# A change to a kernel

A Trainium2 kernel in raw Bass. Each change is traced through the code before it is run; then its result is given, and at the end why.

## The inputs

From the reference program:

~~~python
D_MODEL = 1024
BATCH = 1
SEQ = 256
DEPTH = 1
DEC_BATCH = 8
DEC_SEQ = 4
PAST_LEN = 2048
PAGE_SIZE = 128
HEAD_DIM = 64
N_ATT_HEADS = 12
ATT_WIDTH = N_ATT_HEADS * HEAD_DIM
CONV_GROUPS = 4
CONV_WIDTH = D_MODEL - ATT_WIDTH
CONV_K = 3
DILATION_PATTERNS = ((128, 1), (512, 4), (2048, 16))
WINDOW_MAX = max(w for w, _ in DILATION_PATTERNS)
Q_BLOCK = 128
ROPE_THETA = 10000.0
N_EXPERTS = 32
TOP_K = 4
D_FF = D_MODEL
SWIGLU_ALPHA = 1.702
SWIGLU_LIMIT = 7.0
MOE_BLOCK = 128
NORM_EPS = 1e-6
NEG_INF = -1e30
IN_PROJ_WIDTH = 3 * ATT_WIDTH + 3 * CONV_WIDTH
IN_SPLITS = (ATT_WIDTH, 2 * ATT_WIDTH, 3 * ATT_WIDTH,
             3 * ATT_WIDTH + CONV_WIDTH, 3 * ATT_WIDTH + 2 * CONV_WIDTH)
kernel_name = 'hybrid_dilated_attn_shortconv_moe_step'
_drawn_inputs = setup_inputs
def setup_inputs(seed: int = 0) -> dict:
    key = jax.random.key(seed)
    ks = jax.random.split(key, 32)
    f32 = jnp.float32
    wbuf = min(WINDOW_MAX, PAST_LEN)
    def nrm(k, shape, scale=1.0):
        return jax.random.normal(k, shape, f32) * scale
    L = DEPTH
    return {
        'x_prompt': nrm(ks[0], (BATCH, SEQ, D_MODEL)),
        'x_sample': nrm(ks[1], (DEC_BATCH, DEC_SEQ, D_MODEL)),
        'cache_k': nrm(ks[2], (L, DEC_BATCH, wbuf, N_ATT_HEADS, HEAD_DIM)),
        'cache_v': nrm(ks[3], (L, DEC_BATCH, wbuf, N_ATT_HEADS, HEAD_DIM)),
        'state_conv': nrm(ks[4], (L, DEC_BATCH, CONV_K - 1, CONV_WIDTH)),
        'c_prompt': nrm(ks[5], (BATCH, D_MODEL)),
        'c_sample': nrm(ks[6], (DEC_BATCH, D_MODEL)),
        'w_ada': nrm(ks[7], (L, D_MODEL, 6 * D_MODEL), D_MODEL ** -0.5),
        'b_ada': nrm(ks[8], (L, 6 * D_MODEL), 0.02),
        'g_norm_mix': 1.0 + nrm(ks[9], (L, D_MODEL), 0.02),
        'w_in': nrm(ks[10], (L, D_MODEL, IN_PROJ_WIDTH), D_MODEL ** -0.5),
        'conv_w': nrm(ks[11], (L, CONV_K, CONV_WIDTH), CONV_K ** -0.5),
        'g_attn_out': 1.0 + nrm(ks[12], (L, ATT_WIDTH), 0.02),
        'g_conv_out': 1.0 + nrm(ks[13], (L, CONV_WIDTH), 0.02),
        'w_out': nrm(ks[14], (L, D_MODEL, D_MODEL), D_MODEL ** -0.5),
        'g_norm_ffn': 1.0 + nrm(ks[15], (L, D_MODEL), 0.02),
        'w_router': nrm(ks[16], (L, D_MODEL, N_EXPERTS), D_MODEL ** -0.5),
        'b_router': nrm(ks[17], (L, N_EXPERTS), 0.01),
        'w_gate': nrm(ks[18], (L, N_EXPERTS, D_MODEL, D_FF), D_MODEL ** -0.5),
        'b_gate': nrm(ks[19], (L, N_EXPERTS, D_FF), 0.01),
        'w_up': nrm(ks[20], (L, N_EXPERTS, D_MODEL, D_FF), D_MODEL ** -0.5),
        'b_up': nrm(ks[21], (L, N_EXPERTS, D_FF), 0.01),
        'w_down': nrm(ks[22], (L, N_EXPERTS, D_FF, D_MODEL), D_FF ** -0.5),
        'b_down': nrm(ks[23], (L, N_EXPERTS, D_MODEL), 0.01),
        'g_final': 1.0 + nrm(ks[24], (D_MODEL,), 0.02),
    }
def setup_inputs(seed=0):
    import zlib
    import numpy as np
    out = dict(_drawn_inputs(seed))
    spreads = {}
    factors = {'g_conv_out': 3.043,
     'b_router': 4.713,
     'b_gate': 21.771,
     'b_up': 27.427,
     'b_down': 25.168,
     'g_final': 8.153,
     'g_attn_out': 3.022}
    for name, (base, spread) in spreads.items():
        noise = np.random.default_rng([zlib.crc32(name.encode()), seed]).standard_normal(out[name].shape)
        drawn = base * np.exp(spread * noise) if base else spread * noise
        out[name] = __import__('jax').numpy.asarray(drawn.astype(out[name].dtype))
    for name, factor in factors.items():
        out[name] = (out[name] * factor).astype(out[name].dtype)
    return out
~~~

## The kernel

This version passes the check below. Parts that the changes do not touch are left out, as marked.

~~~python
import math
from contextlib import ExitStack
import concourse.bass as bass
from concourse import mybir
F32 = mybir.dt.float32
I32 = mybir.dt.int32
U32 = mybir.dt.uint32
ALU = mybir.AluOpType
ACT = mybir.ActivationFunctionType
AX = mybir.AxisListType
ds = bass.ds
P = 128
D = 1024
KD = D // P
SEQ = 256
NSEQ = 8
TS = 4
NSAMP = NSEQ * TS
NT = SEQ + NSAMP
HEADS = 12
HD = 64
PAIRS = HEADS // 2
ATT = HEADS * HD
CONV = D - ATT
KA, KC = ATT // P, CONV // P
NIN = 3 * ATT + 3 * CONV
# ... lines 27 to 30 left out
NEG = -1e30
LIMIT = 7.0
ALPHA = 1.702
SCALE = HD ** -0.5
RECENT = 4
# ... lines 36 to 43 stand in the diff
IN_PIECES = NIN // 256
OUT_PIECES = D // 256
FRONT_PIECES = ADA_PIECES + IN_PIECES + OUT_PIECES
EXP_PIECES = 12
EARLY = 8
# ... lines 49 to 55 left out
def program(nc, x_prompt, x_sample, cache_k, cache_v, state_conv, c_prompt, c_sample,
# ... lines 57 to 61 left out
    with ctx:
        def sb(name, shape, dt=F32):
            return ctx.enter_context(nc.sbuf_tensor(name, shape, dt))
        def sem(name):
            return ctx.enter_context(nc.semaphore(name))
        ring = sb("ring", [P, SLOTS, PIECE])
        xT = sb("xT", [P, KD, NT])
        hT = sb("hT", [P, KD, NT])
        NA = (2 * CHUNKS * ATT) + 3 * 3 * ATT + KD * NT
        arena = sb("arena", [P, NA])
        def view(off, *shape):
            n = math.prod(shape)
            a = arena[:, off:off + n]
            if len(shape) == 2:
                a = a.rearrange("p (a b) -> p a b", b=shape[1])
            if len(shape) == 3:
                a = a.rearrange("p (a b c) -> p a b c", b=shape[1], c=shape[2])
            return a
        o_k, o_v = 0, CHUNKS * ATT
        o_z = 2 * CHUNKS * ATT
        o_s = o_z + 9 * ATT
        K = view(o_k, CHUNKS, ATT)
        V = view(o_v, CHUNKS, ATT)
        Z = view(o_z, 3, 3 * ATT)
        scratch = view(o_s, KD, NT)
        xtok = view(o_z, 3, D)
        crow = view(o_z + 3 * D, D)
        csig = view(o_v, D)
        vrows = view(o_z + 4 * D, P)
        srows = view(o_z + 4 * D + P, CONV)
        rstd = view(o_k, NT)
        rstd_c = view(o_k + NT, NT)
        rope1 = view(o_v, ATT)
        rope2 = view(o_v + ATT, ATT)
        BCU = view(o_s, 3 * KC, NT)
        CES = view(o_s + 3 * KC * NT, KC, NSEQ * 6)
        NCS = 2 + 2 * NSEQ
        CO = view(o_s + 3 * KC * NT + KC * NSEQ * 6, KC, NCS)
        COT = view(o_s + 3 * KC * NT + KC * NSEQ * 6 + KC * NCS, CONV)
# ... lines 101 to 108 stand in the diff
        ye = view(o, 3, D)
        brow = [view(o + D * b, D) for b in range(3)]
        o += 3 * D
        gate_rows, up_rows = view(o, D), view(o + D, D)
        o_y = o; o += 2 * D
# ... lines 114 to 143 left out
        xe = view(o_s, KD * NT)
        actT = hT[:, :, :].rearrange("p k n -> p (k n)")
        ytok = view(0, 3, D)
        ident = sb("ident", [P, P])
        ones = sb("ones", [P, P])
        vec = sb("vec", [P, 86])
        mods = sb("mods", [P, 48, 9])
        gs1 = sb("gs1", [P, KD, 9])
        gs2 = sb("gs2", [P, KD, 9])
# ... lines 153 to 163 stand in the diff
        ps = ctx.enter_context(nc.psum_tensor("ps", [P, 8, 512], F32))
        g_mix, g_ffn, g_fin = vec[:, 48:56], vec[:, 56:64], vec[:, 64:72]
        g_cat = vec[:, 72:80]
        taps = vec[:, 80:86]
        piece_in = [sem(f"piece_in{s}") for s in range(SLOTS)]
        pieces_used = sem("pieces_used")
        pe_passed = sem("pe_passed")
        in_rows = sem("in_rows")
        in_x = sem("in_x")
        in_tab = sem("in_tab")
        in_moe = sem("in_moe")
        k_in = [sem(f"k_in{c}") for c in range(CHUNKS)]
        v_in = sem("v_in")
        k_used = sem("k_used")
        v_used = sem("v_used")
        out_kv = sem("out_kv")
        out_end = sem("out_end")
        dve_step = sem("dve_step")
        (vec_T, vec_copied, x_T, x_copied, silu, c_T, c_copied, c_sig,
         ones_set, x_sq, cat_sq, x1_sq, x2_sq, x_ss, att_ss, conv_ss,
         x1_ss, x2_ss, x_std, att_std, conv_std, x1_std, x2_std, h_ready,
         rope_done, qk_samp_T, q_blocks_set, qk_T, qk_copied, conv_rows_T, conv_rows, conv_last,
# ... lines 186 to 189 left out
         bcu_made, bcu_copied, k_stored, conv_stored) = (sem(n) for n in (
            "vec_T", "vec_copied", "x_T", "x_copied", "silu", "c_T", "c_copied", "c_sig",
            "ones_set", "x_sq", "cat_sq", "x1_sq", "x2_sq", "x_ss", "att_ss", "conv_ss",
            "x1_ss", "x2_ss", "x_std", "att_std", "conv_std", "x1_std", "x2_std", "h_ready",
            "rope_done", "qk_samp_T", "q_blocks_set", "qk_T", "qk_copied", "conv_rows_T", "conv_rows", "conv_last",
            "conv_done", "p_scores_made", "p_masked", "p_max", "p_exped", "p_normed", "p_T", "p_T_copied",
            "p_out_made", "p_out_copied", "cat_ready", "x1_ready", "mix_made", "bias_T", "bias_copied", "h2_ready",
            "logits_made", "h2_T", "h2_copied", "selected", "places_made", "gates_T", "acc0_made", "counts_ready",
# ... lines 198 to 208 stand in the diff
        hot_T_made, hot_T_ready = sem("hot_T_made"), sem("hot_T_ready")
        gate_made, up_made, gate_copied, up_copied, gate_T, up_T = (sem(n) for n in (
            "gate_made", "up_made", "gate_copied", "up_copied", "gate_T", "up_T"))
        g_biased, g_clipped, g_sig, u_biased, u_clipped, glu, act_ready = (sem(n) for n in (
            "g_biased", "g_clipped", "g_sig", "u_biased", "u_clipped", "glu", "act_ready"))
        down_made, ye_ready = sem("down_made"), sem("ye_ready")
        comb_made, acc_ready = sem("comb_made"), sem("acc_ready")
        moe_zeros = sem("moe_zeros")
        counts = {}
        def step(ins, signal, by=1):
            ins.then_inc(signal, by)
            counts[signal.name] = counts.get(signal.name, 0) + by
            return counts[signal.name]
# ... lines 222 to 246 left out
        def bank_pair(b, w):
            return ps[:, b:b + 2, :].rearrange("p b c -> p (b c)")[:, 0:w]
        @block.sync
        def _(sp):
            for row, src in ((0, b_ada), (48, g_norm_mix), (56, g_norm_ffn), (64, g_final),
                             (72, g_attn_out), (78, g_conv_out), (80, conv_w)):
                flat = src if len(src.shape) == 1 else src.rearrange(
                    "a b -> (a b)" if len(src.shape) == 2 else "a b c -> (a b c)") \
                    if len(src.shape) < 4 else src
                n = flat.shape[0] // P
                sp.dma_start(vrows[row:row + n, :], flat.rearrange("(r c) -> r c", c=P)).then_inc(in_rows, 16)
            sp.dma_start(crow[0:1, :], c_prompt).then_inc(in_rows, 16)
            sp.dma_start(crow[1:9, :], c_sample).then_inc(in_rows, 16)
            sp.dma_start(srows[0:2 * NSEQ, :], state_conv.rearrange("l b j c -> (l b j) c")).then_inc(in_rows, 16)
            sp.dma_start(ident[:, :], c_ident).then_inc(in_rows, 16)
            sp.dma_start(xtok[:, 0:2, :], x_prompt.rearrange("b (t p) d -> p (b t) d", p=P)).then_inc(in_x, 16)
            sp.dma_start(xtok[0:NSAMP, 2, :], x_sample.rearrange("b t d -> (b t) d")).then_inc(in_x, 16)
            for dst, src in ((rope[:, :, :, :], c_rope), (lcp[:, :], c_lcp), (lcs[:, :], c_lcs), (lcn[:, :, :], c_lcn)):
                sp.dma_start(dst, src).then_inc(in_tab, 16)
            def col_piece(n, w, c):
                sp.dma_start(slot_w(n), w[:, c * 256:(c + 1) * 256].rearrange("(k p) c -> p k c", p=P)) \
                    .then_inc(piece_in[n % SLOTS], 16)
            def free(n):
                if n >= SLOTS:
# ... lines 271 to 278 stand in the diff
                    sp.wait_ge(v_used, s)
                for c in range(CHUNKS):
                    sp.dma_start(V[:, c, :], key_rows(cache_v, s, c)).then_inc(v_in, 16)
            def key_rows(cache, s, c):
                a = cache[0, ds(s, 1), :, :, :].rearrange("o r h e -> (o r) (h e)")
                if c < RECENT:
                    return a[PAST - 512 + c * P:PAST - 512 + (c + 1) * P, :]
                g0 = (c - RECENT) * 32
# ... lines 287 to 293 left out
            sp.wait_ge(h_ready, 1)
            load_k(0)
            sp.wait_ge(rope_done, 6)
# ... lines 297 to 300 left out
            def expert_piece(e, j):
                if isinstance(e, int):
                    sp.wait_ge(pieces_used, FRONT_PIECES - SLOTS + 1 + j)
                else:
                    sp.wait_ge((gate_made, up_made, down_made)[j // 4], UNITS * e)
                r = (j % 4) * 256
                src = (w_gate, w_up, w_down)[j // 4][0, ds(e, 1), r:r + 256, :]
# ... lines 308 to 316 left out
            with sp.Fori(1, NEXP) as e:
# ... lines 318 to 320 left out
        def _(pool):
            pool.wait_ge(rope_done, 6)
            pool.wait_ge(z_copied, 27)
            zk, zv = Z[:, :, ATT:2 * ATT], Z[:, :, 2 * ATT:3 * ATT]
            pool.dma_start(k_prompt.rearrange("l b (t p) h e -> p (l b t) (h e)", p=P), zk[:, 0:2, :]).then_inc(k_stored, 16)
            pool.dma_start(k_sample.rearrange("l b t h e -> (l b t) (h e)"), zk[0:NSAMP, 2, :]).then_inc(k_stored, 16)
            pool.dma_start(v_prompt.rearrange("l b (t p) h e -> p (l b t) (h e)", p=P), zv[:, 0:2, :]).then_inc(out_kv, 16)
            pool.dma_start(v_sample.rearrange("l b t h e -> (l b t) (h e)"), zv[0:NSAMP, 2, :]).then_inc(out_kv, 16)
            pool.wait_ge(conv_rows, 1)
            pool.dma_start(conv_prompt.rearrange("l b j c -> (l b j) c"), COT[0:2, :]).then_inc(conv_stored, 16)
            pool.dma_start(conv_sample.rearrange("l b j c -> (l b j) c"), COT[2:NCS, :]).then_inc(conv_stored, 16)
# ... lines 332 to 338 stand in the diff
                             (brrow[0:1, :], b_router), (iota, c_iota), (tri, c_tri)):
                pool.dma_start(dst, src).then_inc(in_moe, 16)
            for t, (t0, tn) in enumerate(TOK_TILES):
                pool.wait_ge(y_copied, 2 * (t) + 2)
                dst = y_prompt[0, t0:t0 + P, :] if t < 2 else y_sample.rearrange("b t d -> (b t) d")
                pool.dma_start(dst, ytok[0:tn, t, :]).then_inc(out_end, 16)
            pool.wait_ge(out_end, 16 * 3)
        @block.tensor
        def _(te):
            tr = te.transpose
            def take_wait():
                te.sem_inc(pe_passed, 1)
            def mm(out, a, b, first, last):
                return te.matmul(out, a, b, start=first, stop=last)
# ... lines 353 to 416 left out
            for hp in range(PAIRS):
                b = 7 if hp % 2 == 0 else 0
                if hp == 1:
                    te.wait_ge(q_blocks_set, 1)
                if hp >= 2:
                    te.wait_ge(qk_copied, hp - 2 + 1)
                for i in range(4):
                    src = Z[:, i % 2, (i // 2) * ATT + hp * P:(i // 2) * ATT + (hp + 1) * P]
# ... lines 425 to 427 left out
            te.wait_ge(qk_copied, PAIRS - 1 + 1)
# ... lines 429 to 431 left out
            def p_scores(h):
                hp, a = h // 2, HD * (h % 2)
# ... lines 434 to 443 left out
            for h in range(HEADS):
                if h + 1 < HEADS:
                    p_scores(h + 1)
                hp, a = h // 2, HD * (h % 2)
# ... lines 448 to 450 left out
                for i in range(3):
                    last = tr(ps[:, 3 + h % 2, i * P:(i + 1) * P], pP[h % 2][:, i * P:(i + 1) * P], ident[:, :])
                step(last, p_T)
# ... lines 454 to 457 left out
                v0 = 2 * ATT + h * HD
                mm(ps[a:a + HD, ob, 0:P], Z[:, 0, v0:v0 + HD], pPT[h % 2][:, 0:P], True, True)
                for i in range(2):
                    last = mm(ps[a:a + HD, ob, P:2 * P], Z[:, i, v0:v0 + HD],
# ... lines 462 to 537 stand in the diff
            te.wait_ge(cat_ready, KD)
            for c in range(KD):
                n = ADA_PIECES + IN_PIECES + c // 2
                arrived(te, n)
# ... lines 542 to 545 left out
                for k in range(KD):
                    last = mm(ps[:, b, 0:NT], w[:, k, (c % 2) * P:(c % 2 + 1) * P], hT[:, k, :], k == 0, k == KD - 1)
                last.then_inc(pieces_used if c % 2 else mix_made, 1)
            te.wait_ge(in_moe, 16 * 7)
            for j in range(2):
                for k in range(KD):
                    last = tr(ps[:, 0, j * 256 + k * 32:j * 256 + (k + 1) * 32], brow[j][0:NEXP, k * P:(k + 1) * P],
# ... lines 553 to 605 left out
            def tokens_by_weights(e, x, pieces, b, m, wait_pieces, made, by, wait_x=None):
                w = KD * m
                for k in range(KD):
# ... lines 609 to 614 left out
                    for half in range(parts(m)):
                        wc = min(w, 512)
                        for q in range(P // m):
                            c0 = q * w + half * 512
# ... lines 619 to 679 left out
            def expert(e, first, last):
                n = count(e)
                by_width(te, n, lambda N: gate_up(e, N))
                if not last:
                    n1 = count(e + 1)
                    if not first:
                        te.wait_ge(hot_T_ready, UNITS * e)
                        take_wait()
                    by_width(te, n1, lambda N: gather(e + 1, N))
                by_width(te, n, lambda N: rows_T(e, N, len(slot_tiles(N)) - 1))
                if not last:
                    te.wait_ge(xe_ready, KD * e + 2 * KD)
                    take_wait()
                if not first:
# ... lines 694 to 696 left out
                    take_wait()
# ... lines 698 to 706 left out
            for t, (t0, tn) in enumerate(TOK_TILES):
                for j in range(2):
                    for k in range(4):
                        last = tr(ps[0:tn, 1 + 2 * t + j, k * P:(k + 1) * P], hT[:, 4 * j + k, t0:t0 + tn], ident[:, :])
                    step(last, y_T)
        @block.vector
        def _(ve):
            def go(ins, signal=dve_step):
                ve.wait_ge(signal, step(ins, signal))
            def TT(out, a, b, op):
# ... lines 717 to 723 stand in the diff
            go(ve.tensor_copy(cst[:, :], ps[:, 0, 96:128]), vec_copied)
            ve.wait_ge(c_sig, 1)
            go(TT(crow[0:9, :], crow[0:9, :], csig[0:9, :], ALU.mult), silu)
            ve.wait_ge(c_T, 1)
            go(ve.tensor_copy(cT[:, :, :], ps[:, 1, 0:128].rearrange("p (k c) -> p k c", c=16)[:, :, 0:9]), c_copied)
            def recip(r, std):
                ve.wait_ge(std, 1)
                go(ve.reciprocal(r, r))
# ... lines 732 to 735 left out
            go(TT(hT[:, :, :], xT[:, :, :], bc_k(rstd), ALU.mult))
# ... lines 737 to 746 left out
            def modulate(gs, f, name):
# ... lines 748 to 750 left out
                go(TT(samp(hT), samp(hT), per_seq(gs[:, :, 1:9]), ALU.mult))
                go(TT(samp(hT), samp(hT), per_seq(mods[:, f:f + 8, 1:9]), ALU.add), name)
            modulate(gs1, 0, h_ready)
            ve.wait_ge(in_tab, 16 * 4)
            for part in range(2):
                ve.wait_ge(z_copied, 3 * (3 * part + 2) + 3)
                for t, (t0, tn) in enumerate(TOK_TILES):
                    x = Z[0:tn, t, part * ATT:(part + 1) * ATT].rearrange("p (h e) -> p h e", e=HD)
                    r1 = rope1[0:tn, :].rearrange("p (h e) -> p h e", e=HD)
                    r2 = rope2[0:tn, :].rearrange("p (h e) -> p h e", e=HD)
                    H = HD // 2
                    def table(i, e0, n):
                        return rope[0:tn, t, i, e0:e0 + n].unsqueeze(1).to_broadcast([tn, HEADS, n])
                    go(TT(r1, x, table(0, 0, HD), ALU.mult))
                    go(TT(r2[:, :, 0:H], x[:, :, H:HD], table(1, 0, H), ALU.mult))
# ... lines 766 to 774 stand in the diff
            go(TT(ces[:, :, :, 2:6], samp(BCU[:, 2:4, :]), samp(BCU[:, 4:6, :]), ALU.mult))
            go(TT(BCU[:, 4:6, 0:SEQ], BCU[:, 2:4, 0:SEQ], BCU[:, 4:6, 0:SEQ], ALU.mult))
            go(ve.tensor_copy(CO[:, :, 0:2], BCU[:, 4:6, SEQ - 2:SEQ]))
            go(ve.tensor_copy(CO[:, :, 2:NCS].rearrange("p c (s j) -> p c s j", j=2), ces[:, :, :, 4:6]), conv_last)
            for c in range(KC):
                w = [taps[:, KC * j + c:KC * j + c + 1] for j in range(3)]
                y, cu = hT[:, KA + c, 0:SEQ], BCU[:, 4 + c, 0:SEQ]
                go(ve.tensor_scalar(y, cu, w[2], None, ALU.mult))
                for j in (1, 0):
                    d = 2 - j
                    go(ve.scalar_tensor_tensor(y[:, d:SEQ], cu[:, 0:SEQ - d], w[j], y[:, d:SEQ], ALU.mult, ALU.add))
                y = hT[:, KA + c, SEQ:NT].rearrange("p (s t) -> p s t", t=TS)
                go(ve.tensor_scalar(y, ces[:, c, :, 2:6], w[2], None, ALU.mult))
                for j in (1, 0):
                    go(ve.scalar_tensor_tensor(y, ces[:, c, :, j:j + 4], w[j], y, ALU.mult, ALU.add))
            go(TT(hT[:, KA:KD, :], hT[:, KA:KD, :], BCU[:, 0:2, :], ALU.mult), conv_done)
            blocks = ((0, 128), (128, 256))
            def p_mask(h):
# ... lines 793 to 796 left out
                go(ve.scalar_tensor_tensor(b, ps[:, 1 + h % 2, 0:384], SCALE, lcp[:, :], ALU.mult, ALU.add), p_masked)
                for i, (c0, cn) in enumerate(blocks):
                    go(ve.tensor_reduce(stat[:, 4 * (h % 2) + i:4 * (h % 2) + i + 1], b[:, c0:c0 + cn], AX.X, ALU.max,
                                        negate=True), p_max)
            def p_norm(h):
                b, s = pP[h % 2], stat[:, 4 * (h % 2) + 2:4 * (h % 2) + 4]
                ve.wait_ge(p_exped, 2 * (h) + 2)
                go(ve.reciprocal(s, s))
                for i, (c0, cn) in enumerate(blocks):
                    go(ve.tensor_scalar(b[:, c0:c0 + cn], b[:, c0:c0 + cn], s[:, i:i + 1], None, ALU.mult), p_normed)
            p_mask(0)
            for h in range(HEADS):
                if h + 1 < HEADS:
# ... lines 810 to 854 stand in the diff
            recip(rstd_c, conv_std)
            for k in range(KD):
                go(ve.scalar_tensor_tensor(hT[:, k, :], hT[:, k, :], g_cat[:, k:k + 1],
                                           rstd if k < KA else rstd_c, ALU.mult, ALU.mult), cat_ready)
            def residual(k, src, f, name):
                go(ve.scalar_tensor_tensor(xT[:, k, 0:SEQ], src[:, 0:SEQ], mods[:, f + k, 0:1], xT[:, k, 0:SEQ],
                                           ALU.mult, ALU.add))
                t = tmp32
                go(TT(t.rearrange("p (s t) -> p s t", t=TS), src[:, SEQ:NT].rearrange("p (s t) -> p s t", t=TS),
                      mods[:, f + k, 1:9].unsqueeze(2).to_broadcast([P, NSEQ, TS]), ALU.mult))
                go(TT(xT[:, k, SEQ:NT], xT[:, k, SEQ:NT], t, ALU.add), name)
            tmp32 = gs1[:, 0:4, :].rearrange("p a b -> p (a b)")[:, 0:NSAMP]
# ... lines 867 to 916 left out
            def one_hot_gated(e, N):
                for i, (s0, m) in enumerate(slot_tiles(N)):
# ... lines 919 to 927 left out
                    TT(hg, hg, one(G, e).to_broadcast([P, 3, P]), ALU.mult).then_inc(onehot_g, unit(N))
            def copy_up(e, N, i):
                m = slot_tiles(N)[i][1]
                ve.wait_ge(up_made, UNITS * e + unit(N) * (i + 1))
                ve.tensor_copy(up_rows[:, 0:KD * m], bank_pair(2, KD * m)).then_inc(up_copied, unit(N))
            def swiglu(e, N, i):
# ... lines 934 to 939 left out
                def bias(t, p):
                    t = one(t[:, 4 * p:4 * p + 4, :] if nq == 1 else t, e)
                    return t.rearrange("p (q c) o -> p c q o", q=nq).to_broadcast([P, w // P, nq, m])
                for p in range(parts(m)):
# ... lines 944 to 947 left out
                    TT(r(tg[:, 0:w]), r(ps[:, p, 0:w]), bias(bgT, p), ALU.add).then_inc(g_biased, by)
# ... lines 949 to 951 left out
                    TT(r(tu[:, 0:w]), r(ps[:, 2 + p, 0:w]), bias(buT, p), ALU.add).then_inc(u_biased, by)
# ... lines 953 to 955 left out
                    TT(sg[:, 0:w], sg[:, 0:w], tg[:, 0:w], ALU.mult).then_inc(glu, by)
# ... lines 957 to 992 left out
        def _(se):
            def go(ins, signal):
                se.wait_ge(signal, step(ins, signal))
            def copy(out, in_, signal):
                return step(se.copy(out, in_), signal)
# ... lines 998 to 1027 left out
            for hp in range(PAIRS):
                se.wait_ge(qk_T, hp + 1)
                b = 7 if hp % 2 == 0 else 0
                dst = Z[:, 0:2, :].rearrange("p t (i c) -> p i t c", i=3)[:, 0:2, :, hp * P:(hp + 1) * P]
                copy(dst, ps[:, b, :].rearrange("p (i t c) -> p i t c", i=2, t=2), qk_copied)
            se.wait_ge(conv_rows_T, 1)
            copy(COT[0:NCS, :], ps[0:NCS, 0, 0:CONV], conv_rows)
            blocks = ((0, 128), (128, 256))
            def p_exp(h):
                b = pP[h % 2]
                se.wait_ge(p_max, 2 * (h) + 2)
                for i, (c0, cn) in enumerate(blocks):
                    s = 4 * (h % 2)
                    step(se.activation(b[:, c0:c0 + cn], b[:, c0:c0 + cn], ACT.Exp, bias=stat[:, s + i:s + i + 1],
                                          accum_out=stat[:, s + 2 + i:s + 3 + i]), p_exped)
            p_exp(0)
            for h in range(HEADS):
                if h + 1 < HEADS:
                    p_exp(h + 1)
                hp, a = h // 2, HD * (h % 2)
                se.wait_ge(p_T, h + 1)
# ... lines 1049 to 1086 stand in the diff
            se.wait_ge(x1_ready, KD - 1 + 1)
            squares(xT, x1_sq)
            std(rstd2, 1, D, x1_ss, x1_std)
            se.wait_ge(moe_zeros, 1)
            for i in range(6):
# ... lines 1092 to 1094 left out
                copy(h2tok[0:tn, t, j * 512:(j + 1) * 512], ps[0:tn, 3 + i % 4, :], h2_copied)
            for t, (t0, tn) in enumerate(TOK_TILES):
                se.wait_ge(gates_less_max, t + 1)
                step(se.activation(gates[0:tn, t, :], gates[0:tn, t, :], ACT.Exp, accum_out=gsum[0:tn, t:t + 1]), gates_exp)
            se.wait_ge(places_made, 1)
            copy(GT[0:NEXP, :], ps[0:NEXP, 1, 0:NT], gates_T)
# ... lines 1101 to 1107 left out
            def copy_x(e, N):
                n = gather_width(N)
                per = 512 // n
                for g in range(0, KD, per):
                    se.wait_ge(gathered, KD * e + g + per)
                    se.copy(xe[:, g * n:(g + per) * n], ps[:, 6 + (g // per) % 2, 0:per * n]).then_inc(xe_ready, per)
            def copy_gate(e, N, i):
                m = slot_tiles(N)[i][1]
                se.wait_ge(gate_made, UNITS * e + unit(N) * (i + 1))
                se.copy(gate_rows[:, 0:KD * m], bank_pair(0, KD * m)).then_inc(gate_copied, unit(N))
# ... lines 1118 to 1124 left out
            def copy_hot(e, N):
                for i, (s0, m) in enumerate(slot_tiles(N)):
                    se.wait_ge(hot_T_made, UNITS * e + unit(N) * (i + 1))
                    for q in range(P // m):
                        r = slice(q * m, (q + 1) * m)
                        se.copy(bd_tile(m, i)[r, q, :], ps[r, 6 + i % 2, 0:NT]).then_inc(hot_T_ready, unit(N) * m // P)
            def copy_y(e, N):
                for i, (s0, m) in enumerate(slot_tiles(N)):
                    se.wait_ge(down_made, UNITS * e + unit(N) * (i + 1))
                    se.copy(ye[:, i, 0:KD * m], bank_pair(4, KD * m)).then_inc(ye_ready, unit(N))
# ... lines 1135 to 1164 left out
def constants():
    import numpy as np
    def log_count(dist):
        n = sum(((dist >= 0) & (dist <= w) & (dist % d == 0)).astype(np.int64) for w, d in ((128, 1), (512, 4), (2048, 16)))
        return np.where(n > 0, np.log(np.maximum(n, 1)), NEG).astype(np.float32)
    out = {"c_ident": np.eye(P, dtype=np.float32),
           "c_tri": np.triu(np.ones((P, P), np.float32), 1),
           "c_iota": np.broadcast_to(np.arange(NT, dtype=np.float32), (P, NT))}
    half = HD // 2
    inv = np.float32(10000.0) ** (-np.arange(half, dtype=np.float32) / np.float32(half))
    rope = np.zeros((P, 3, 2, HD), np.float32)
    for t in range(3):
        pos = P * t + np.arange(P) if t < 2 else PAST + np.arange(P) % TS
        ang = pos.astype(np.float32)[:, None] * inv[None, :]
        cos, sin = np.cos(ang), np.sin(ang)
        rope[:, t, 0] = np.concatenate([cos, cos], 1)
        rope[:, t, 1] = np.concatenate([-sin, sin], 1)
# ... lines 1182 to 1193 stand in the diff
    return out
def kernel(**inputs):
    import numpy as np
    import concourse.bacc as bacc
    from concourse.bass_utils import run_bass_kernel_spmd
    nc = bacc.Bacc("TRN2", target_bir_lowering=False, num_devices=1)
    arrays, args = {}, []
    for name, a in [(n, inputs[n]) for n in _INS] + list(constants().items()):
        a = np.ascontiguousarray(a)
# ... lines 1203 to 1209 left out
~~~

## The check

Each version is built for the chip and then run in the instruction-level simulator with its race detector on. The run must end, and the outputs must be finite and agree with the reference within bounds. A version can fail by a data race, a semaphore race, a deadlock, NaN or inf, wrong values, a read of memory that it has not written, or a refusal by the build. The simulator fills memory that was never written with NaN and refuses most reads of bytes that still belong to an earlier tile.

## Change 1, to the kernel above

~~~diff
--- before.py
+++ after.py
@@ -36,8 +36,10 @@
 CHUNKS = RECENT + (PAST - 512) // 16 * 4 // P
 KEYS = CHUNKS * P
 NEWCHUNK = CHUNKS
-ROWS = HEADS * TS
-COLS = PAIRS * 8
+SETS = 4
+HPS = HEADS // SETS
+QR = HPS * TS
+HALF_D = CHUNKS - 2
 SLOTS = 12
 PIECE = KD * 256
 ADA_PIECES = 6 * D // 256
@@ -101,8 +103,11 @@
         pP = [view(o_s + 384 * b, 384) for b in range(2)]
         pPT = [view(o_s + 768 + 384 * b, 384) for b in range(2)]
         KT = [view(o_s + ATT * b, PAIRS, P) for b in range(2)]
-        ST = view(o_s + 2 * ATT, CHUNKS + 1, COLS)
         sP = view(o_z + 2 * 3 * ATT, KEYS + NSAMP)
+        PT = view(o_z, CHUNKS + 1, P)
+        qb = view(o_z + (CHUNKS + 1) * P, 8, 32)
+        o_sb = view(o_z + (CHUNKS + 1) * P + 256, HPS * HD)
+        qb_all = view(o_z + 3 * ATT, NSEQ, 8 * QR)
         o = 0
         h2tok = view(o, 3, D); o += 3 * D
         acc = view(o, KD, NT); o += KD * NT
@@ -153,11 +158,10 @@
         cT = sb("cT", [P, KD, 9])
         rope = sb("rope", [P, 3, 2, HD])
         lcp = sb("lcp", [P, 384])
-        lcs = sb("lcs", [ROWS, KEYS])
-        lcn = sb("lcn", [ROWS, NSEQ, NSAMP])
-        qblk = sb("qblk", [P, PAIRS, NSEQ, 8])
+        lcs = sb("lcs", [P, KEYS])
+        lcn = sb("lcn", [P, NSEQ, NSAMP])
+        qTs = sb("qTs", [P, PAIRS, NSAMP])
         kTs = sb("kTs", [P, PAIRS, NSAMP])
-        PT = sb("PT", [P, CHUNKS + 1, COLS])
         cst = sb("cst", [P, 2 * NSEQ * KC])
         stat = sb("stat", [P, 16])
         eps = sb("eps", [P, 1])
@@ -198,11 +202,10 @@
             "gates_less_max", "gates_exp", "x2_ready", "y_ready", "y_T", "y_copied", "z_made", "z_copied",
             "bcu_made", "bcu_copied", "k_stored", "conv_stored"))
         kt_copied_a, kt_copied_d = sem("kt_copied_a"), sem("kt_copied_d")
-        st_made, st_copied = sem("st_made"), sem("st_copied")
-        s_made, s_masked, s_neg, s_exp, s_sum, s_ready = (sem(n) for n in (
-            "s_made", "s_masked", "s_neg", "s_exp", "s_sum", "s_ready"))
-        pt_made, pt_copied, o_copied = (sem(n) for n in (
-            "pt_made", "pt_copied", "o_copied"))
+        st_made, qb_zero, qb_made, qb_ready, s_made, s_masked, s_neg, s_exp, s_recip = (sem(n) for n in (
+            "st_made", "qb_zero", "qb_made", "qb_ready", "s_made", "s_masked", "s_neg", "s_exp", "s_recip"))
+        pt_made, pt_copied, o_scaled, o_T, o_copied = (sem(n) for n in (
+            "pt_made", "pt_copied", "o_scaled", "o_T", "o_copied"))
         onehot, onehot_g = sem("onehot"), sem("onehot_g")
         hot_copies = sem("hot_copies")
         gathered, xe_ready = sem("gathered"), sem("xe_ready")
@@ -271,8 +274,8 @@
                     sp.wait_ge(pieces_used, n - SLOTS + 1)
             def load_k(s):
                 for c in range(CHUNKS):
-                    if (not isinstance(s, int) or s > 0) and c < RECENT:
-                        sp.wait_ge(k_used, (s - 1) * CHUNKS + (c + 1 if c < RECENT - 1 else CHUNKS))
+                    if not isinstance(s, int) or s > 0:
+                        sp.wait_ge(k_used, (s - 1) * CHUNKS + c + 1)
                     sp.dma_start(K[:, c, :], key_rows(cache_k, s, c)).then_inc(k_in[c], 16)
             def load_v(s):
                 if not isinstance(s, int) or s > 0:
@@ -332,7 +335,7 @@
             pool.wait_ge(k_stored, 16 * 2)
             pool.wait_ge(out_kv, 16 * 2)
             pool.wait_ge(conv_stored, 16 * 2)
-            pool.wait_ge(o_copied, 2 * NSEQ)
+            pool.wait_ge(o_copied, 2 * HPS * NSEQ)
             for dst, src in ((brow[0][0:NEXP, :], b_gate[0]), (brow[1][0:NEXP, :], b_up[0]),
                              (brow[2][0:NEXP, :], b_down[0]),
                              (wr, w_router[0].rearrange("(k p) e -> p k e", p=P)),
@@ -462,76 +465,93 @@
                               pPT[h % 2][:, (1 + i) * P:(2 + i) * P], i == 0, i == 1)
                 step(last, p_out_made)
             te.wait_ge(p_out_copied, HEADS)
-            te.wait_ge(conv_rows, 1)
-            te.wait_ge(q_blocks_set, 1)
             def keys_T(s, c):
                 te.wait_ge(k_in[c], 16 * (s + 1))
-                n = CHUNKS * s + c
-                if not isinstance(s, int) or n >= 2:
-                    te.wait_ge(kt_copied_a, n - 1)
-                    te.wait_ge(kt_copied_d, n - 1)
-                b = 2 * KB(c)
+                if c >= 2:
+                    te.wait_ge(kt_copied_a, CHUNKS * s + c - 1)
+                    if c >= 4:
+                        te.wait_ge(kt_copied_d, HALF_D * s + c - 3)
+                elif not isinstance(s, int) or s > 0:
+                    te.wait_ge(kt_copied_a, CHUNKS * s)
+                    te.wait_ge(kt_copied_d, HALF_D * s)
+                b = 2 * (c % 2)
                 for hp in range(PAIRS):
                     last = tr(ps[:, b + hp // 4, (hp % 4) * P:(hp % 4 + 1) * P], K[:, c, hp * P:(hp + 1) * P], ident[:, :])
                 last.then_inc(k_used, 1)
-            def KB(c):
-                return c % 2
-            def q_blocks(s, hp):
-                if isinstance(s, int):
-                    return qblk[:, hp, s, :]
-                return qblk[:, hp, ds(s, 1), :].rearrange("p o c -> p (o c)")
-            def front(s):
+            def scores_of(out, keys):
+                for o in range(2):
+                    for j in range(SETS):
+                        half, jp = divmod(j, 2)
+                        last = mm(out(j), qb[:, 2 * j + o, :], keys(3 * half + jp + o), o == 0, o == 1)
+                return last
+            def scores(s, c):
+                te.wait_ge(kt_copied_a, CHUNKS * s + c + 1)
+                if c >= 2:
+                    te.wait_ge(kt_copied_d, HALF_D * s + c - 1)
+                if c == 0:
+                    te.wait_ge(qb_ready, s + 1)
+                    if not isinstance(s, int) or s > 0:
+                        te.wait_ge(s_masked, 3 * s)
+                    take_wait()
+                b, c0 = 5 + c // 4, (c % 4) * P
+                scores_of(lambda j: ps[32 * j:32 * j + 32, b, c0:c0 + P],
+                          lambda hp: KT[c % 2][:, hp, :]).then_inc(st_made, 1)
+            def scores_new():
+                scores_of(lambda j: ps[32 * j:32 * j + 32, 6, 384:384 + NSAMP],
+                          lambda hp: kTs[:, hp, :]).then_inc(s_made, 1)
+            def probs_T(s):
+                te.wait_ge(s_exp, s + 1)
                 if not isinstance(s, int) or s > 0:
-                    te.wait_ge(st_copied, 2 * s)
-                    te.wait_ge(kt_copied_a, CHUNKS * s)
-                    te.wait_ge(kt_copied_d, CHUNKS * s)
-                for c in range(CHUNKS + 1):
-                    if c < CHUNKS:
-                        keys_T(s, c)
+                    te.wait_ge(o_copied, 2 * HPS * s)
+                take_wait()
+                for c in range(CHUNKS):
+                    tr(ps[:, 4 + 3 * (c // 4), (c % 4) * P:(c % 4 + 1) * P], sP[:, c * P:(c + 1) * P], ident[:, :])
+                tr(ps[0:NSAMP, 7, 384:512], sP[:, KEYS:KEYS + NSAMP], ident[:, :]).then_inc(pt_made, 1)
+            def values(s):
+                te.wait_ge(v_in, 16 * CHUNKS * (s + 1))
+                te.wait_ge(pt_copied, 3 * s + 3)
+                take_wait()
+                w = HPS * HD
+                for c in range(CHUNKS):
+                    for j in range(SETS):
+                        mm(ps[32 * j:32 * j + 32, 4, 0:w], PT[:, c, 32 * j:32 * j + 32],
+                           V[:, c, w * j:w * j + w], c == 0, False)
+                for j in range(SETS):
+                    last = mm(ps[32 * j:32 * j + 32, 4, 0:w], PT[0:NSAMP, CHUNKS, 32 * j:32 * j + 32],
+                              Z[0:NSAMP, 2, 2 * ATT + w * j:2 * ATT + w * j + w], False, True)
+                last.then_inc(v_used, 1)
+            def outputs_T(s):
+                te.wait_ge(o_scaled, s + 1)
+                take_wait()
+                for i in range(HPS):
+                    for a in range(2):
+                        last = mm(ps[a * HD:(a + 1) * HD, 7, i * P:(i + 1) * P], o_sb[:, i * HD:(i + 1) * HD],
+                                  ident[:, :], True, True)
+                last.then_inc(o_T, 1)
+            for c in range(CHUNKS):
+                keys_T(0, c)
+                if c >= 1:
+                    scores(0, c - 1)
+            scores(0, CHUNKS - 1)
+            scores_new()
+            def sequence(s):
+                for c in range(CHUNKS):
+                    keys_T(s + 1, c)
                     if c >= 1:
-                        n = CHUNKS * s + c
-                        te.wait_ge(kt_copied_a, n)
-                        te.wait_ge(kt_copied_d, n)
-                        for hp in range(PAIRS):
-                            last = mm(ps[:, 4, (c - 1) * COLS + 8 * hp:(c - 1) * COLS + 8 * hp + 8],
-                                      KT[KB(c - 1)][:, hp, :], q_blocks(s, hp), True, True)
-                        last.then_inc(st_made, 1)
-                for hp in range(PAIRS):
-                    last = mm(ps[0:NSAMP, 4, CHUNKS * COLS + 8 * hp:CHUNKS * COLS + 8 * hp + 8],
-                              kTs[:, hp, :], q_blocks(s, hp), True, True)
-                last.then_inc(st_made, 1)
-                te.wait_ge(st_copied, 2 * s + 2)
-                if not isinstance(s, int) or s > 0:
-                    te.wait_ge(s_masked, 3 * s)
-                    take_wait()
-                for c in range(CHUNKS):
-                    tr(ps[0:ROWS, 5 + c // 4, (c % 4) * P:(c % 4 + 1) * P], ST[:, c, :], ident[:, :])
-                tr(ps[0:ROWS, 6, 384:416], ST[0:NSAMP, CHUNKS, :], ident[0:NSAMP, 0:NSAMP]).then_inc(s_made, 1)
-            def back(s):
-                te.wait_ge(s_ready, s + 1)
-                if not isinstance(s, int) or s > 0:
-                    te.wait_ge(o_copied, 2 * s)
-                    take_wait()
-                for c in range(CHUNKS):
-                    tr(ps[:, 7, c * COLS:(c + 1) * COLS], sP[0:ROWS, c * P:(c + 1) * P], ident[0:ROWS, 0:ROWS])
-                tr(ps[0:NSAMP, 7, CHUNKS * COLS:(CHUNKS + 1) * COLS], sP[0:ROWS, KEYS:KEYS + NSAMP],
-                   ident[0:ROWS, 0:ROWS]).then_inc(pt_made, 1)
-                te.wait_ge(v_in, 16 * CHUNKS * (s + 1))
-                te.wait_ge(pt_copied, 2 * s + 2)
-                for hp in range(PAIRS):
-                    out = ps[:, 7, 384 + 8 * hp:384 + 8 * hp + 8]
-                    for c in range(CHUNKS):
-                        mm(out, V[:, c, hp * P:(hp + 1) * P], PT[:, c, 8 * hp:8 * hp + 8], c == 0, False)
-                    last = mm(out, Z[0:NSAMP, 2, 2 * ATT + hp * P:2 * ATT + (hp + 1) * P],
-                              PT[0:NSAMP, CHUNKS, 8 * hp:8 * hp + 8], False, True)
-                last.then_inc(v_used, 1)
-            front(0)
-            front(1)
-            back(0)
+                        scores(s + 1, c - 1)
+                    if c == 3:
+                        probs_T(s)
+                    if c == 4:
+                        values(s)
+                scores(s + 1, CHUNKS - 1)
+                scores_new()
+                outputs_T(s)
+            sequence(0)
             with te.Fori(1, NSEQ - 1) as s:
-                front(s + 1)
-                back(s)
-            back(NSEQ - 1)
+                sequence(s)
+            probs_T(NSEQ - 1)
+            values(NSEQ - 1)
+            outputs_T(NSEQ - 1)
             te.wait_ge(cat_sq, KD // 2)
             sumsq(scratch, range(KA), 0, att_ss)
             sumsq(scratch, range(KA, KD), 1, conv_ss)
@@ -717,7 +737,6 @@
                 return ve.tensor_tensor(out, a, b, op)
             go(ve.memset(ones[:, :], 1.0))
             go(ve.memset(eps[:, :], EPS), ones_set)
-            go(ve.memset(qblk[:, :, :, :], 0.0))
             ve.wait_ge(vec_T, 1)
             go(ve.tensor_copy(vec[:, :], ps[:, 0, 0:86]))
             ces = CES.rearrange("p c (s j) -> p c s j", j=6)
@@ -766,9 +785,7 @@
                     go(TT(r2[:, :, H:HD], x[:, :, 0:H], table(1, H, H), ALU.mult))
                     go(TT(x, r1, r2, ALU.add), rope_done)
             ve.wait_ge(qk_samp_T, 1)
-            q6 = ps[:, 0, 0:192].rearrange("p (h s t) -> p h s t", h=PAIRS, t=TS)
-            go(ve.tensor_copy(qblk[0:HD, :, :, 0:TS], q6[0:HD]))
-            go(ve.tensor_copy(qblk[HD:P, :, :, TS:2 * TS], q6[HD:P]))
+            go(ve.tensor_copy(qTs[:, :, :], ps[:, 0, 0:192].rearrange("p (h n) -> p h n", h=PAIRS)))
             go(ve.tensor_copy(kTs[:, :, :], ps[:, 0, 192:384].rearrange("p (h n) -> p h n", h=PAIRS)), q_blocks_set)
             ve.wait_ge(bcu_copied, 6)
             go(ve.tensor_copy(ces[:, :, :, 0:2], cst[:, :].rearrange("p (c s j) -> p c s j", c=KC, j=2)))
@@ -810,45 +827,63 @@
                     p_mask(h + 1)
                 p_norm(h)
             ve.wait_ge(p_out_made, HEADS - 1 + 1)
-            def v_front(s):
-                for c in range(CHUNKS):
-                    ve.wait_ge(k_used, CHUNKS * s + c + 1)
-                    if not isinstance(s, int) or CHUNKS * s + c >= 2:
-                        ve.wait_ge(st_made, st_before(s, c))
-                    ve.tensor_copy(KT[c % 2][:, 4:6, :], ps[:, 2 * (c % 2) + 1, 0:256].rearrange("p (h n) -> p h n", h=2)) \
-                        .then_inc(kt_copied_d, 1)
+            go(ve.memset(qb, 0.0), qb_zero)
+            go(ve.memset(qb_all, 0.0), qb_zero)
+            blocks_all = qb_all.rearrange("p s (b j o r) -> p s b (j o) r", b=2, j=2, o=2)
+            for jp in range(2):
+                for i in range(HPS):
+                    lp, a = divmod(3 * jp + i, 2)
+                    r = slice(a * HD, (a + 1) * HD)
+                    q = qTs[r, :, :].rearrange("p (b k) (s t) -> p b k s t", b=2, t=TS)[:, :, lp, :, :]
+                    step(ve.tensor_copy(blocks_all[r, :, :, 2 * jp + lp - jp, TS * i:TS * i + TS],
+                                        q.rearrange("p b s t -> p s b t")), qb_made)
+            def v_keys(s, c):
+                ve.wait_ge(k_used, CHUNKS * s + c + 1)
+                ve.tensor_copy(KT[c % 2][:, 0:4, :], ps[:, 2 * (c % 2), :].rearrange("p (h n) -> p h n", h=4)) \
+                    .then_inc(kt_copied_d, 1)
+            def v_mask(s):
                 ve.wait_ge(s_made, s + 1)
                 if not isinstance(s, int) or s > 0:
                     ve.wait_ge(pt_made, s)
-                n = s if isinstance(s, int) else ds(s, 1)
                 new = lcn[:, s, :] if isinstance(s, int) else lcn[:, ds(s, 1), :].rearrange("p o n -> p (o n)")
-                for dst, src, tab in ((sP[0:ROWS, 0:512], ps[0:ROWS, 5, :], lcs[:, 0:512]),
-                                      (sP[0:ROWS, 512:KEYS], ps[0:ROWS, 6, 0:KEYS - 512], lcs[:, 512:KEYS]),
-                                      (sP[0:ROWS, KEYS:KEYS + NSAMP], ps[0:ROWS, 6, 384:416], new)):
+                for dst, src, tab in ((sP[:, 0:512], ps[:, 5, :], lcs[:, 0:512]),
+                                      (sP[:, 512:KEYS], ps[:, 6, 0:KEYS - 512], lcs[:, 512:KEYS]),
+                                      (sP[:, KEYS:KEYS + NSAMP], ps[:, 6, 384:416], new)):
                     ve.scalar_tensor_tensor(dst, src, SCALE, tab, ALU.mult, ALU.add).then_inc(s_masked, 1)
                 ve.wait_ge(s_masked, 3 * s + 3)
-                ve.tensor_reduce(stat[0:ROWS, 8:9], sP[0:ROWS, :], AX.X, ALU.max, negate=True).then_inc(s_neg, 1)
-            def st_before(s, c):
-                return (CHUNKS + 1) * s + c - 1 if c >= 2 else (CHUNKS + 1) * s
-            def v_norm(s):
+                ve.tensor_reduce(stat[:, 8:9], sP, AX.X, ALU.max, negate=True).then_inc(s_neg, 1)
+            def v_scale(s):
                 ve.wait_ge(s_exp, s + 1)
-                ve.reciprocal(stat[0:ROWS, 10:11], stat[0:ROWS, 9:10]).then_inc(s_sum, 1)
-                ve.wait_ge(s_sum, s + 1)
-                ve.tensor_scalar(sP[0:ROWS, :], sP[0:ROWS, :], stat[0:ROWS, 10:11], None, ALU.mult).then_inc(s_ready, 1)
-            def v_back(s):
+                ve.reciprocal(stat[:, 10:11], stat[:, 9:10]).then_inc(s_recip, 1)
+                ve.wait_ge(s_recip, s + 1)
                 ve.wait_ge(v_used, s + 1)
-                o = ps[:, 7, 384:432].rearrange("p (h a t) -> p h a t", h=PAIRS, a=2)
-                c = slice(SEQ + 4 * s, SEQ + 4 * s + 4) if isinstance(s, int) else ds(4 * s + SEQ, 4)
-                for a in range(2):
-                    ve.tensor_copy(hT[a * HD:(a + 1) * HD, 0:PAIRS, c], o[a * HD:(a + 1) * HD, :, a, :]).then_inc(o_copied, 1)
-            v_front(0)
-            v_norm(0)
-            with ve.Fori(0, NSEQ - 1) as s:
-                v_front(s + 1)
-                v_norm(s + 1)
-                v_back(s)
-            v_back(NSEQ - 1)
-            ve.wait_ge(o_copied, 2 * NSEQ)
+                ve.tensor_scalar(o_sb, ps[:, 4, 0:HPS * HD], stat[:, 10:11], None, ALU.mult).then_inc(o_scaled, 1)
+            def v_outputs(s):
+                ve.wait_ge(o_T, s + 1)
+                n = slice(SEQ + 4 * s, SEQ + 4 * s + 4) if isinstance(s, int) else ds(4 * s + SEQ, 4)
+                for jp in range(2):
+                    for i in range(HPS):
+                        lp, a = divmod(3 * jp + i, 2)
+                        r = slice(a * HD, (a + 1) * HD)
+                        src = ps[r, 7, i * P:(i + 1) * P].rearrange("p (b j r) -> p b j r", b=2, j=2)
+                        dst = hT[r, 0:PAIRS, n].rearrange("p (b k) t -> p b k t", b=2)
+                        ve.tensor_copy(dst[:, :, lp, :], src[:, :, jp, TS * i:TS * i + TS]).then_inc(o_copied, 1)
+            for c in range(2, CHUNKS):
+                v_keys(0, c)
+            def sequence(s):
+                v_mask(s)
+                for c in range(2, CHUNKS):
+                    v_keys(s + 1, c)
+                    if c == 4:
+                        v_scale(s)
+                v_outputs(s)
+            sequence(0)
+            with ve.Fori(1, NSEQ - 1) as s:
+                sequence(s)
+            v_mask(NSEQ - 1)
+            v_scale(NSEQ - 1)
+            v_outputs(NSEQ - 1)
+            ve.wait_ge(o_copied, 2 * HPS * NSEQ)
             go(ve.memset(bd_all, 0.0))
             go(ve.memset(h2tok[:, 2, :], 0.0), moe_zeros)
             recip(rstd, att_std)
@@ -1049,38 +1084,49 @@
                 copy(pPT[h % 2], ps[:, 3 + h % 2, 0:384], p_T_copied)
                 se.wait_ge(p_out_made, h + 1)
                 copy(hT[a:a + HD, hp, 0:SEQ], ps[a:a + HD, 5 + h % 2, 0:SEQ], p_out_copied)
-            def st_before(s, c):
-                return (CHUNKS + 1) * s + c - 1 if c >= 2 else (CHUNKS + 1) * s
-            def a_front(s):
-                for c in range(CHUNKS):
-                    se.wait_ge(k_used, CHUNKS * s + c + 1)
-                    if not isinstance(s, int) or CHUNKS * s + c >= 2:
-                        se.wait_ge(st_made, st_before(s, c))
-                    se.copy(KT[c % 2][:, 0:4, :], ps[:, 2 * (c % 2), :].rearrange("p (h n) -> p h n", h=4)) \
-                        .then_inc(kt_copied_a, 1)
-                se.wait_ge(st_made, (CHUNKS + 1) * s + CHUNKS + 1)
+            def a_q_blocks(s):
+                if isinstance(s, int):
+                    src = qb_all[:, s, :]
+                else:
+                    src = qb_all[:, ds(s, 1), :].rearrange("p o n -> p (o n)")
                 if not isinstance(s, int) or s > 0:
                     se.wait_ge(s_made, s)
-                se.copy(ST[:, 0:CHUNKS, :], ps[:, 4, 0:CHUNKS * COLS].rearrange("p (c n) -> p c n", n=COLS)) \
-                    .then_inc(st_copied, 1)
-                se.copy(ST[0:NSAMP, CHUNKS, :], ps[0:NSAMP, 4, CHUNKS * COLS:(CHUNKS + 1) * COLS]).then_inc(st_copied, 1)
+                se.copy(qb[:, :, 0:QR], src.rearrange("p (g r) -> p g r", r=QR)).then_inc(qb_ready, 1)
+            def a_keys(s, c):
+                se.wait_ge(k_used, CHUNKS * s + c + 1)
+                b = 2 * (c % 2)
+                if c < 2:
+                    se.copy(KT[c % 2], bank_pair(b, ATT).rearrange("p (h n) -> p h n", n=P)).then_inc(kt_copied_a, 1)
+                else:
+                    se.copy(KT[c % 2][:, 4:6, :], ps[:, b + 1, 0:256].rearrange("p (h n) -> p h n", h=2)) \
+                        .then_inc(kt_copied_a, 1)
             def a_exp(s):
                 se.wait_ge(s_neg, s + 1)
-                se.activation(sP[0:ROWS, :], sP[0:ROWS, :], ACT.Exp, bias=stat[0:ROWS, 8:9],
-                              accum_out=stat[0:ROWS, 9:10]).then_inc(s_exp, 1)
-            def a_back(s):
+                se.activation(sP, sP, ACT.Exp, bias=stat[:, 8:9], accum_out=stat[:, 9:10]).then_inc(s_exp, 1)
+            def a_probs(s):
                 se.wait_ge(pt_made, s + 1)
-                se.copy(PT[:, 0:CHUNKS, :], ps[:, 7, 0:CHUNKS * COLS].rearrange("p (c n) -> p c n", n=COLS)).then_inc(pt_copied, 1)
-                se.copy(PT[0:NSAMP, CHUNKS, :], ps[0:NSAMP, 7, CHUNKS * COLS:(CHUNKS + 1) * COLS]).then_inc(pt_copied, 1)
-            se.wait_ge(conv_stored, 16 * 2)
-            a_front(0)
-            a_exp(0)
-            with se.Fori(0, NSEQ - 1) as s:
-                a_front(s + 1)
-                a_back(s)
-                a_exp(s + 1)
-            a_back(NSEQ - 1)
-            se.wait_ge(o_copied, 2 * NSEQ)
+                se.copy(PT[:, 0:4, :], ps[:, 4, :].rearrange("p (c n) -> p c n", n=P)).then_inc(pt_copied, 1)
+                se.copy(PT[:, 4:CHUNKS, :], ps[:, 7, 0:384].rearrange("p (c n) -> p c n", n=P)).then_inc(pt_copied, 1)
+                se.copy(PT[0:NSAMP, CHUNKS, :], ps[0:NSAMP, 7, 384:512]).then_inc(pt_copied, 1)
+            se.wait_ge(qb_zero, 2)
+            se.wait_ge(qb_made, 2 * HPS)
+            a_q_blocks(0)
+            for c in range(CHUNKS):
+                a_keys(0, c)
+            def sequence(s):
+                a_q_blocks(s + 1)
+                for c in range(CHUNKS):
+                    a_keys(s + 1, c)
+                    if c == 1:
+                        a_exp(s)
+                    if c == 3:
+                        a_probs(s)
+            sequence(0)
+            with se.Fori(1, NSEQ - 1) as s:
+                sequence(s)
+            a_exp(NSEQ - 1)
+            a_probs(NSEQ - 1)
+            se.wait_ge(o_copied, 2 * HPS * NSEQ)
             squares(hT, cat_sq)
             std(rstd, 0, ATT, att_ss, att_std)
             std(rstd_c, 1, CONV, conv_ss, conv_std)
@@ -1182,12 +1228,12 @@
     out["c_rope"] = rope
     q, k = np.arange(P)[:, None], np.arange(P)[None, :]
     out["c_lcp"] = np.concatenate([log_count(q - k), log_count(q + P - k), log_count(q - k)], 1)
-    t = np.arange(ROWS)[:, None] % TS
+    t = np.arange(P)[:, None] % TS
     p = np.arange(P)
     key = [PAST - 512 + c * P + p for c in range(RECENT)] + \
           [((c * P + p) // 4) * 16 + p % 4 for c in range(CHUNKS - RECENT)]
     out["c_lcs"] = log_count(PAST + t - np.concatenate(key)[None, :])
-    new = np.full((ROWS, NSEQ, NSAMP), NEG, np.float32)
+    new = np.full((P, NSEQ, NSAMP), NEG, np.float32)
     for s in range(NSEQ):
         new[:, s, TS * s:TS * s + TS] = log_count(t - np.arange(TS)[None, :])
     out["c_lcn"] = new
~~~

### Trace

**1. Hunks in order.**
- Constants: `SETS`=4, `HPS`=3, `QR`=12, `HALF_D`=CHUNKS−2=5. CHUNKS = 4 + 96·4//128 = 7 and KEYS = 896.
- Arena: `ST` goes. `PT`, `qb`, `o_sb` and `qb_all` become views over Z.
- SBUF tensors: `lcs` and `lcn` grow to 128 rows, `qTs` replaces `qblk`, and the standalone `PT` goes.
- Semaphores: the `st_copied` group goes. `qb_zero`, `qb_made`, `qb_ready`, `s_recip`, `o_scaled` and `o_T` come in.
- SP and Pool: new `k_used` count; `o_copied` target 2·3·8 = 48.
- TE: scores in quadrants (banks 5, 6), `probs_T` (banks 4, 7), `values` (bank 4), `outputs_T` (bank 7). The `conv_rows` and `q_blocks_set` waits go.
- Vector: query blocks, key copies for c≥2, mask, scale, outputs.
- ACT: query blocks, key copies, exp, probability copies. The `conv_stored` wait goes.
- Constants: table rows become 128.

**2. Arena addresses.** o_z = 2·7·768 = 10752, and o_s = 10752+6912 = 17664. `PT` takes 1024 words from o_z, `qb` 256, `o_sb` 192, ending at 1472, inside Z tile 0's q and k (0..1536). `qb_all` takes 2304..3072, which is tile 1's q. `sP` takes 4608..5536, tile 2 columns 0..928, below the sample values at column 1536. Do prompt readers finish first? Vector passes `ve.wait_ge(p_out_made, HEADS - 1 + 1)` before its memsets, and matmuls complete in program order, so the score reads are done. The prompt values at 1536..2304 are untouched.

**3. Query blocks.** Set j holds heads 3j..3j+2. j=0 uses pairs 0,1; j=1 uses 1,2; j=2 uses 3,4; j=3 uses 4,5. `keys(3 * half + jp + o)` gives these. For head 3jp+i, `divmod` gives lp, and index 2jp+lp−jp equals 2jp+o with o=lp−jp. The unused 20 columns per block are zero through `ve.memset(qb, 0.0)`, so all 128 rows of `sP` are finite. ACT waits for `qb_zero` 2 and `qb_made` 6. Row r has t=r%4, as in the tables. Refill of `qb` for s+1 waits for `s_made` ≥ s+1, after `scores_new`.

**4. Key buffers without `st_made` waits.** Can a copy overwrite `KT` still being read? TE order is keys_T(c), scores(c−1). `k_used` from keys_T(c) follows scores(c−2), the last reader of `KT[c%2]`. For s+1, c=0 it follows scores(s,6). Matmuls complete in order, so `k_used` orders it. PSUM the other way, at s=0: c=2 waits `kt_copied_a` ≥1; c=4 waits a≥3 and d≥1; c=6 waits a≥5 and d≥3. At s=1, c=0 waits a≥7, d≥5. Each covers the last copies out of the same banks: those of chunk c−2, and at s=1, c=0 those of chunk 6 of s=0. For c≥2 Vector reads bank 2(c%2) and ACT the next bank, so they do not collide; for c=0 and 1 ACT alone copies, from both banks. `load_k` at s=1 waits for `k_used` c+1, which is exact.

**5. Accumulation flags.** `scores_of` runs o=0 for four quadrants, then o=1. The Trainium skill's PSUM page says the clear covers one bank and only the written quadrants, so the four open groups do not disturb each other. `values` has one group per quadrant in bank 4, started at c=0 and ended by the K=32 new-token matmul. Clean.

**6. Bank reuse.** `scores(s+1,0)` waits for `s_masked` ≥ 3(s+1) before bank 5. `probs_T(s)` waits for `o_copied` ≥ 6s, covering `v_scale` (bank 4) and `v_outputs` (bank 7). `values` waits for `pt_copied` 3s+3, so ACT has left both banks. `sP` is rewritten after `pt_made` s. `stat` column 9 is rewritten only after `s_neg`, which follows the previous reciprocal on Vector.

**7. Deadlock?** Sequence(0): Vector masks on `s_made` 1. ACT fills qb(1), copies keys 0 and 1, then exp on `s_neg`. TE's scores(1,2) needs ACT's chunk 2 after that exp, and the exp needs only the mask. probs_T(0) at c=3 releases `a_probs`; values(0) at c=4 releases `v_scale`, which follows v_keys(4). keys_T(5) needs only earlier copies. outputs_T follows, then `v_outputs`. Middle trips have the same shape. At the end v_mask(7), a_exp(7), probs_T(7), a_probs(7), values(7), v_scale(7), outputs_T(7) form a chain. No cycle.

**8. Output mapping.** `outputs_T` gives the transpose of head slot i at both 64-row halves. Vector selects (b, jp, 4i..4i+4) and writes pair 3b+lp. This matches step 3. Operands keep partition starts 0 or 64.

**9. Removed TE waits.** `q_blocks_set` is already waited at hp==1. `conv_rows` is incremented by an ACT copy ahead of the head copies; ACT is strict FIFO, and `te.wait_ge(p_out_copied, HEADS)` follows it. Covered.

**10. Removed ACT wait on `conv_stored`.** What did it protect? COT starts at o_s + 1728 + 96 + 36 = o_s+1860 and runs 256 words to 2116. Old `ST` was at o_s+1536..1920 and overlapped it. New `KT` ends at o_s+1536, so the attention loop no longer touches COT. Is anything later still relying on that wait?

**11. Following it.** `scratch = view(o_s, KD, NT)` covers o_s..o_s+2304, including all of COT. After the loop ACT runs `se.wait_ge(o_copied, 2 * HPS * NSEQ)` and `squares(hT, cat_sq)`, whose result TE reads as `sumsq(scratch, range(KA), ...)` and `range(KA, KD)`. COT falls in slices k=6 and 7 (1728..2304). Pool's `pool.dma_start(conv_sample..., COT[2:NCS, :])` and the `conv_prompt` DMA read those bytes and signal only `conv_stored`.

**12. Another path?** Pool waits for `conv_stored`, then `o_copied`, then issues the MoE loads; TE consumes `in_moe` after `cat_ready`, which follows the squares. `o_copied` comes from Vector, whose printed chain through TE, ACT and the K/V loads contains no `conv_stored` wait. `conv_rows` orders only the start of the DMA. On ACT every line from the COT copy to the squares is printed, and none waits for it. Hidden lines of SP, TE and the body of `squares` cannot be checked. The DMA page of the Trainium skill gives the completion semaphore as the ordering available, so the long loop in between is elapsed time, not an order.

**13. Weighing.** Attention arithmetic, banks and counts close. The unordered pair is the conv-state store's DMA reads of COT against ACT's later write of `scratch`. Values would probably come out right in time, but an ordering check should report the pair. The forecast is a data race; the remaining doubt is an unseen wait.

Verdict before the run: it fails with a data race (chance of passing: 24 in 100).

### Result

The version failed with a data race.

~~~text
RaceCondition: Single-core race (core 0)
WRITE(arena) without proper synchronization with prior op READ(arena) that updates out_kv to 16, but this WRITE only waited on out_kv >= 0. The prior op is SDMA packets on SWDGE queue 0 (qPoolDynamic) engines 0,1,2,3,4,5,6,7,8,9,10,11,12,13,14,15 (#2 on engine 0).
Prior Instruction I-307 :  PL DMACopy out=[dt.float32@out_3_set:[[768, 128], [98304, 2], [1, 768]]] in=[dt.float32@arena_set+12288:[[19968, 128], [2304, 2], [1, 768]]] queue=qPoolDynamic mode=Copy oob_is_err=True cce_op=AluOpType.bypass single_packet=False ant_dge_precooked=False  update:S[out_kv]+=16
Current Instruction I-6809 : DVE Memset wait:S[o_copied]>=48 out=[dt.float32@arena_set+10496:[[19968, 128], [1, 2304]]] mode=Const constant=0  update:S[dve_step]++1
~~~

## Trying a fix

The message pairs Pool's `v_prompt` DMA, which reads the arena from 12288 (o_z 10752 + 1536, the prompt values) and raises `out_kv` to 16, with Vector's `go(ve.memset(bd_all, 0.0))`, which writes 10496 to 12800 after `o_copied` 48. Before the change ACT waited for `conv_stored` 32; those stores follow the value stores in every ring of Pool's queue, so their increments implied that the earlier reads were over. ACT's later increments carried that to `o_copied`. Deleting `se.wait_ge(conv_stored, 16 * 2)` removed it. Steps 10 to 13 follow the deletion only to COT and `scratch`, a second pair that it opens. A repair must put both semaphores before `o_copied` 48. ACT's last `a_exp` precedes Vector's last scale and the squares, so one place serves both pairs and leaves the loop free.

~~~diff
--- before.py
+++ after.py
@@ -1125,4 +1125,6 @@
             with se.Fori(1, NSEQ - 1) as s:
                 sequence(s)
+            se.wait_ge(out_kv, 16 * 2)
+            se.wait_ge(conv_stored, 16 * 2)
             a_exp(NSEQ - 1)
             a_probs(NSEQ - 1)
~~~

Both counts are full totals, so all four stores have finished reading. `s_exp` 8 then reaches Vector before its last outputs and the memset, and ACT's own order covers `scratch`. Pool issues the stores without needing anything from the loop, so no cycle arises. `k_stored` likely has its own earlier ACT wait, since the query and key copies overwrite those bytes. The remaining doubt is a fault after the memset that the stopped run never reached. Chance of passing: 86 in 100.

The patched version passed the check.

The run confirms that both races, the reported one and any at `scratch`, are absent with the two waits (not run on a chip). It proves neither wait alone, and the `k_stored` remark guesses at left-out lines. "A repair must put both semaphores before `o_copied` 48" is too strong: `out_kv` could be waited on Vector just before the memset, `conv_stored` on ACT just before `squares`. Nor are both semaphores needed: by the ring order described above, ACT's wait for `conv_stored` 32 alone, in the same place, also puts the reads of the value stores before the memset, as it did before the change (not run). The chosen place cures the fault but holds the last sequence's exp for the stores.

## Why change 1 failed

The rule rests on the DMA page of the Trainium skill, by which, in one queue of one SDMA engine, a later descriptor's completion shows that an earlier one has finished reading: a write over bytes that a DMA reads must be ordered after those reads, for example by that DMA's completion semaphore or by the full count of a later DMA that follows it in every ring it uses. After the change `o_copied` 48 carries neither for Pool's value stores. Before it, ACT's wait for `conv_stored` protected the value rows indirectly, because in each ring a later packet's write comes after an earlier packet's read.

On a chip the order is missing too, but the stores begin before all eight sequences, so harm depends on timing (not run).

The trace in hindsight. The forecast was right, but by another pair. Steps 10 to 12 found the deleted `conv_stored` wait and followed it to COT against `scratch`; the message reports the V rows against `bd_all`. The pass missed that the same wait also stood in for `out_kv`, and never examined Vector's memset after the loop. Step 2's "The prompt values at 1536..2304 are untouched" holds for the loop's views and was not carried past it. The COT pair is a likely second race that no run shows; the patched version lacks it, since ACT waits for `conv_stored` before `squares`. The layout of `bd_all` was left out.

To carry over. When a change deletes a wait on a DMA store's semaphore, list every earlier store on that queue the wait also covered, and check each later write to their source bytes, including clears after the changed loop.
